# A change to a kernel

A Trainium2 kernel in Tile. Each change is traced through the code before it is run; then its result is given, and at the end why.

## The inputs

From the reference program:

~~~python
D_MODEL = 1024
BATCH = 1
SEQ = 1024
DEPTH = 1
HEAD_DIM = 64
D_MIX = D_MODEL
GDN_HEADS = (D_MIX // 2) // HEAD_DIM
GDN_WIDTH = GDN_HEADS * HEAD_DIM
SWA_Q_HEADS = (D_MIX - GDN_WIDTH) // HEAD_DIM
SWA_KV_HEADS = 2
SWA_GROUP = SWA_Q_HEADS // SWA_KV_HEADS
SWA_WIDTH = SWA_Q_HEADS * HEAD_DIM
SWA_KV_WIDTH = SWA_KV_HEADS * HEAD_DIM
WINDOW = 128
CONV_WIDTH = 4
CHUNK = 64
D_FF = ((8 * D_MODEL // 3 + 255) // 256) * 256
PROJ_WIDTH = 4 * GDN_WIDTH + 2 * GDN_HEADS + SWA_WIDTH + 2 * SWA_KV_WIDTH
EPS = 1e-6
kernel_name = 'hymba_gdn_swa_adaln'
_drawn_inputs = setup_inputs
def setup_inputs(seed: int = 0) -> dict:
    key = jax.random.key(seed)
    ks = jax.random.split(key, 20)
    f32 = jnp.float32
    nrm = lambda k, shape, scale: jax.random.normal(k, shape, f32) * scale
    gain = lambda k, shape: 1.0 + 0.1 * jax.random.normal(k, shape, f32)
    a_init = jax.random.uniform(ks[6], (DEPTH, GDN_HEADS), f32, 1.0, 16.0)
    dt = jnp.exp(jax.random.uniform(ks[7], (DEPTH, GDN_HEADS), f32, np.log(1e-3), np.log(1e-1)))
    return {
        'x': nrm(ks[0], (BATCH, SEQ, D_MODEL), 1.0),
        'c': nrm(ks[1], (BATCH, D_MODEL), 1.0),
        'w_ada': nrm(ks[2], (DEPTH, D_MODEL, 6 * D_MODEL), D_MODEL ** -0.5),
        'b_ada': nrm(ks[3], (DEPTH, 6 * D_MODEL), 0.1),
        'norm1_w': gain(ks[4], (DEPTH, D_MODEL)),
        'w_in': nrm(ks[5], (DEPTH, D_MODEL, PROJ_WIDTH), D_MODEL ** -0.5),
        'conv_w': nrm(ks[8], (DEPTH, CONV_WIDTH, 1, 3 * GDN_WIDTH), CONV_WIDTH ** -0.5),
        'a_log': jnp.log(a_init),
        'dt_bias': dt + jnp.log(-jnp.expm1(-dt)),
        'gdn_norm_w': gain(ks[9], (DEPTH, HEAD_DIM)),
        'q_norm_w': gain(ks[10], (DEPTH, HEAD_DIM)),
        'k_norm_w': gain(ks[11], (DEPTH, HEAD_DIM)),
        'sinks': nrm(ks[12], (DEPTH, SWA_Q_HEADS), 1.0),
        'w_out': nrm(ks[13], (DEPTH, D_MIX, D_MODEL), D_MIX ** -0.5),
        'norm2_w': gain(ks[14], (DEPTH, D_MODEL)),
        'w_gate': nrm(ks[15], (DEPTH, D_MODEL, D_FF), D_MODEL ** -0.5),
        'w_up': nrm(ks[16], (DEPTH, D_MODEL, D_FF), D_MODEL ** -0.5),
        'w_down': nrm(ks[17], (DEPTH, D_FF, D_MODEL), D_FF ** -0.5),
    }
def setup_inputs(seed=0):
    import zlib
    import numpy as np
    out = dict(_drawn_inputs(seed))
    spreads = {}
    factors = {'q_norm_w': 5.361, 'k_norm_w': 5.981, 'sinks': 26.984}
    for name, (base, spread) in spreads.items():
        noise = np.random.default_rng([zlib.crc32(name.encode()), seed]).standard_normal(out[name].shape)
        drawn = base * np.exp(spread * noise) if base else spread * noise
        out[name] = __import__('jax').numpy.asarray(drawn.astype(out[name].dtype))
    for name, factor in factors.items():
        out[name] = (out[name] * factor).astype(out[name].dtype)
    return out
~~~

## The kernel

This version passes the check below. Parts that the changes do not touch are left out, as marked.

~~~python
from contextlib import ExitStack
import concourse.bass as bass
import concourse.tile as tile
from concourse import mybir
from concourse.masks import make_identity
from concourse._compat import with_exitstack
F32 = mybir.dt.float32
F32R = mybir.dt.float32r
BF16 = mybir.dt.bfloat16
I32 = mybir.dt.int32
AF = mybir.ActivationFunctionType
ALU = mybir.AluOpType
AX = mybir.AxisListType
PSUM = bass.MemoryType.PSUM
P = 128
T = 1024
TH = 512
D = 1024
KT = D // P
H = 8
HD = 64
# ... lines 22 to 29 stand in the diff
NSK = 272
@with_exitstack
# ... lines 32 to 45 left out
):
    nc = tc.nc
    pe, dve, act, pool, sp = nc.tensor, nc.vector, nc.scalar, nc.gpsimd, nc.sync
    cp = ctx.enter_context(tc.tile_pool(name="cp", bufs=1))
    wp = ctx.enter_context(tc.tile_pool(name="wp", bufs=2))
    p8 = ctx.enter_context(tc.tile_pool(name="p8", bufs=4))
# ... lines 52 to 58 stand in the diff
        return p4.tile(list(shape), dt, tag="s4" + tag, name=name, bufs=2)
    def t2(name):
# ... lines 61 to 72 stand in the diff
        return bank(t, name)
    def r(ap):
        return ap.bitcast(F32R)
    def bc(ap, shape):
        return ap.broadcast_to(list(shape))
    def half(hf):
        return slice(hf * TH, hf * TH + TH)
    ctx.enter_context(tc.manual_schedule(engines={mybir.EngineType.PE}))
    ident = cp.tile([P, P], F32, name="ident")
# ... lines 82 to 91 left out
    cmask = cp.tile([P, HD], F32, name="cmask")
    pool.memset(cmask, 0.0)
# ... lines 94 to 105 stand in the diff
    sp.dma_start(out=sml, in_=small)
    load_x(0)
    rv = cp.tile([P, 24], F32, name="rv")
    sp.dma_start(out=rv, in_=rowvec.partition_broadcast(P))
    o = 0
    b_ada = sml[:, o:o + 48]; o += 48
    n1w = sml[:, o:o + 8]; o += 8
    n2w = sml[:, o:o + 8]; o += 8
# ... lines 114 to 118 left out
    alog_r = rv[:, 0:8]
    dtb_r = rv[:, 8:16]
    sink_r = rv[:, 16:24]
    def rsqrt(out, x, n, name):
        tmp = cp.tile([P, 3, 32], F32, tag="rsq", name=f"rsq_{name}", bufs=2)
        y, t, hx = (tmp[:, i, 0:n] for i in range(3))
        dve.tensor_scalar(out=y.bitcast(I32), in0=x.bitcast(I32), scalar1=-0.5, scalar2=1597463007.0,
                          op0=ALU.mult, op1=ALU.add)
        dve.tensor_scalar(out=hx, in0=x, scalar1=-0.5, scalar2=None, op0=ALU.mult)
# ... lines 128 to 143 stand in the diff
    def mm3(out, lhs, rhs, first, last):
        pe.matmul(out, lhsT=r(lhs[0]), rhs=r(rhs[0]), start=first, stop=False)
# ... lines 146 to 149 left out
    def unit(ps, w, rhs, nk=KT):
        for k in range(nk):
            mm3(ps, wpart(w, k), rhs(k), k == 0, k == nk - 1)
            if k < nk - 1:
                yield
    def run(gen):
        for _ in gen:
            pass
    modc = cp.tile([P, 48], F32, name="modc")
    a1 = cp.tile([P, KT], F32, name="a1")
    a2 = cp.tile([P, KT], F32, name="a2")
# ... lines 161 to 163 left out
    for g in range(2):
        ps = sm(f"ps_c{g}")
        for i in range(4):
            pe.transpose(out=ps[:, i * P:(i + 1) * P], in_=bc(c_col[:, 4 * g + i:4 * g + i + 1], (P, P)), identity=ident)
        act.activation(out=cb[:, half(g)], in_=ps, func=AF.Copy)
# ... lines 169 to 175 stand in the diff
                                     accum_out=modc[:, u:u + 1])
# ... lines 177 to 194 stand in the diff
        for i in range(4):
            pe.transpose(out=pr[:, i * P:(i + 1) * P], in_=bc(rs[:, i:i + 1], (P, P)), identity=ident)
# ... lines 197 to 215 stand in the diff
            pe.matmul(ps[:, i:i + 1], lhsT=ssum[:, i * P:(i + 1) * P], rhs=ones1, start=True, stop=True)
        rs = rstd(ps, f"n1_{hf}")
        yield
        rows[hf] = rstd_row(rs, f"n1_{hf}", q)
# ... lines 220 to 236 stand in the diff
        tk = slice((i % 4) * P, (i % 4) * P + P)
        mm3(ps[:, 0:NSK], (hi[:, tk], lo[:, tk]), (wk_hi[:, k], wk_lo[:, k]), k == 0, k == KT - 1)
# ... lines 239 to 274 left out
    ZD = tc.dram_tile([4, P, T], F32, name="ZD")
# ... lines 276 to 278 left out
        sp.dma_start(out=ZD[p, :, half(hf)], in_=z)
    qss = {}
    def wquery_evac(p, hf, ps):
        if hf == 0:
            qss[p] = t4(f"qs{p}", tag="c")
# ... lines 284 to 303 stand in the diff
    w8 = p8.tile([P, 2, KT, P], F32, tag="s8", name="w_s2")
    w4 = [t4(f"w_s3{x}", (P, KT, P)) for x in "hl"]
    ktok = t4("ktok", (P, NB, P))
    vs = t4("vs", (P, NB, P))
    ps_u = [bank(t, f"ps_{kind}{p}_0") for t, (kind, p) in zip(("u", "sw", "u", "sw"), START)]
    ps_s = [sm(f"ps_skv{i}", i) for i in range(3)]
    def start_mm(u, k):
        if u < 4:
            mm3(ps_u[u], wpart(wg[u], k), h_hl(0)(k), k == 0, k == KT - 1)
# ... lines 313 to 357 stand in the diff
            skv_mm(ps, i, k)
            if k < KT - 1:
                yield
        skv_out(ps, i)
        yield
    def chain(*gens):
        for g in gens:
            yield from g
    def tok(name):
        return cp.tile([P, H, NB], F32, name=name)
# ... lines 368 to 373 left out
    def token_gen():
        tsc = t4("tsc", (P, 16, H, NB), tag="a")
        xa, eb, ab, ue, ss_, s2, lp, gt = (tsc[:, n] for n in range(8))
        ealog = tsc[:, 8, :, 0]
        grow = tsc[:, 10:14].rearrange("p a h b -> p (a h b)").rearrange("p (a t) -> p a t", a=2)
        dve.tensor_tensor(out=xa, in0=abt[:, :, 0:8].rearrange("p b h -> p h b"),
                          in1=bc(dtb_r.unsqueeze(2), (P, H, NB)), op=ALU.add)
# ... lines 381 to 388 stand in the diff
        dve.reciprocal(out=ss_, in_=ss_)
        dve.tensor_tensor(out=ss_, in0=ss_, in1=ue, op=ALU.mult)
# ... lines 391 to 419 left out
        sp.dma_start(out=Rd, in_=drow[64:128])
# ... lines 421 to 424 left out
    def load_row(q, p, name):
        row = t4(name, tag="e")
# ... lines 427 to 429 left out
    AQ = tc.dram_tile([H, NB, P, 2, HD], F32, name="AQ")
    KD = tc.dram_tile([NB, P, 512], F32, name="KD")
# ... lines 432 to 439 stand in the diff
                pe.transpose(out=ps[:, i * P:(i + 1) * P], in_=src(4 * g + i), identity=ident)
            sq = t2(f"sq_{name}{g}")
# ... lines 442 to 449 stand in the diff
        for g in range(2):
            ps = sm(f"psr_{name}{g}", q[g])
            for i in range(4):
                pe.transpose(out=ps[:, i * P:(i + 1) * P], in_=wide[:, 4 * g + i].rearrange("p j d -> p (j d)"),
                             identity=ident)
# ... lines 455 to 457 left out
    def pair_stats(p):
        kn = kns[p]
        ee = ees[p] = t4(f"ee{p}", (P, 2, NB, HD), tag="a")
# ... lines 461 to 464 left out
        pool.tensor_tensor(out=ee, in0=ee, in1=bc(gtok[:, 2 * p:2 * p + 2].unsqueeze(3), (P, 2, NB, HD)), op=ALU.subtract)
        eef = ee.rearrange("p j b c -> p (j b) c")
# ... lines 467 to 473 stand in the diff
        rsqrt(rn.rearrange("p a b -> p (a b)"), st.rearrange("p a b -> p (a b)"), 32, f"g{p}")
        for j in range(2):
# ... lines 476 to 487 stand in the diff
        scale_rows(kn, rn[:, 0:2], f"k{p}")
# ... lines 489 to 492 left out
    def pair_products(p):
        kn, kb, ee = kns.pop(p), kq.pop(p), ees.pop(p)
# ... lines 495 to 514 left out
        sp.dma_start(out=KQ[:, :, p].rearrange("b s x -> s b x"), in_=kb)
# ... lines 516 to 524 left out
    def solve():
        lanes = [t4(f"lanes{g}", (P, 32, 32), tag="e") for g in range(2)]
        AQv = AQ.rearrange("h b (par g r) x c -> par g (h b) r x c", par=2, g=2)
        for g in range(2):
            for par in range(2):
                sp.dma_start(out=lanes[g][par * 64:par * 64 + 64], in_=AQv[par, g][:, :, par, g * 32:(g + 1) * 32])
# ... lines 531 to 542 stand in the diff
        dve.tensor_copy(out=xn_, in_=lanes[0].rearrange("p a b -> p b a"))
        for g in range(2):
            sp.dma_start(out=XT[:, g], in_=lanes[g])
        sp.dma_start(out=XN, in_=xn_)
    def value_gen(p):
        vt = vts.pop(p)
        bv = t4(f"bv{p}", (P, NB, 2, HD), tag="b")
        for g in range(2):
            pt = sm(f"pt_v{p}{g}")
            for i in range(4):
                b = 4 * g + i
                pe.transpose(out=pt[:, i * P:(i + 1) * P], in_=vt[:, b * P:(b + 1) * P], identity=ident)
            dve.tensor_tensor(out=bv[:, 4 * g:4 * g + 4], in0=pt.rearrange("p (b j d) -> p b j d", b=4, j=2),
                              in1=bc(beta[:, 2 * p:2 * p + 2, 4 * g:4 * g + 4].rearrange("p j b -> p b j").unsqueeze(3),
                                     (P, 4, 2, HD)), op=ALU.mult)
        sp.dma_start(out=BV[:, :, p * P:(p + 1) * P].rearrange("b s x -> s b x"), in_=bv.rearrange("p b j d -> p b (j d)"))
        yield
# ... lines 560 to 562 left out
    def key_gen():
# ... lines 564 to 572 left out
        for v in range(2):
# ... lines 574 to 579 left out
            for g in range(2):
# ... lines 581 to 586 left out
                dve.scalar_tensor_tensor(out=r(ks[v][:, 1, half(g)]), in0=ps, scalar=wqk, in1=ks[v][:, 0, half(g)],
                                         op0=ALU.mult, op1=ALU.subtract)
# ... lines 589 to 628 stand in the diff
        st = cp.tile([P, 2, NB], F32, tag="stq", name=f"stq{p}", bufs=2)
        tok_sumsq(lambda b: q[:, b * P:(b + 1) * P], st, f"sq{p}", (2, 3))
        for j in range(2):
            dve.tensor_scalar(out=st[:, j], in0=st[:, j], scalar1=HD * EPS, scalar2=SLOPE(2 * p + j) ** 2,
                              op0=ALU.add, op1=ALU.mult)
        rn = cp.tile([P, 2, NB], F32, tag="rnq_", name=f"rnq{p}", bufs=2)
        rsqrt(rn.rearrange("p a b -> p (a b)"), st.rearrange("p a b -> p (a b)"), 16, f"s{p}")
        yield
        scale_rows(q, rn, f"s{p}", (2, 3))
        qh, ql = (t4(f"q{x}{p}", tag="d") for x in "hl")
        act.activation(out=r(qh), in_=q, func=AF.Copy)
        pool.tensor_tensor(out=r(ql), in0=q, in1=qh, op=ALU.subtract)
        pool.dma_start(out=QS[0, p], in_=r(qh))
        pool.dma_start(out=QS[1, p], in_=r(ql))
        yield
# ... lines 644 to 650 left out
    slopes = cp.tile([P, H], F32, name="slopes")
# ... lines 652 to 666 stand in the diff
    XTv = XT.rearrange("(q h b) g r c -> q b g r h c", q=2, h=H)
# ... lines 668 to 677 left out
        sp.dma_start(out=aqb, in_=AQ[:, b].rearrange("h p x c -> p h x c"))
# ... lines 679 to 685 left out
        ps = sm(f"psm{b}", 2)
# ... lines 687 to 697 left out
        ps = sm(f"psn{b}", 2)
# ... lines 699 to 711 left out
    def scan_chunk(c):
        b, par = c // 2, c % 2
        if par == 0:
            kvq = p8.tile([P, 4, 512], F32, tag="s8", name=f"kvq{b}")
            sp.dma_start(out=kvq[:, 0], in_=KD[b])
            sp.dma_start(out=kvq[:, 1], in_=BV[b])
# ... lines 718 to 724 stand in the diff
        on = zon[:, 1].rearrange("p a t -> p (a t)")
        rs = slice(par * 64, par * 64 + 64)
        os_ = slice(64 - par * 64, 128 - par * 64)
        s0, s1 = S[c % 2], S[(c + 1) % 2]
        pk = sm(f"pk{c}", 1)
# ... lines 730 to 740 left out
        if c < 15:
# ... lines 742 to 747 left out
            for j in range(2):
                js = slice(j * 64, j * 64 + 64)
# ... lines 750 to 753 left out
        for h in range(H):
            hs = slice(h * HD, h * HD + HD)
            pe.matmul(po[os_, hs], lhsT=aqb[rs, h, 1 - par], rhs=rvt[rs, 1, hs], start=True, stop=True)
# ... lines 757 to 762 stand in the diff
        act.activation(out=sq, in_=on, func=AF.Square)
# ... lines 764 to 772 left out
        dve.tensor_tensor(out=fo, in0=fo, in1=rq, op=ALU.mult)
        on3 = on.rearrange("p (h d) -> p h d", h=H)
        pool.tensor_tensor(out=on3, in0=on3, in1=bc(fo.unsqueeze(2), (P, H, HD)), op=ALU.mult)
        yield
        pt = sm(f"pot{b}", 2)
        for p in range(4):
            pe.transpose(out=pt[:, p * P:(p + 1) * P], in_=on[:, p * P:(p + 1) * P], identity=ident)
        p4_, z4 = (ap.rearrange("p a (s c) -> p a s c", s=2) for ap in (pt.rearrange("p (a t) -> p a t", a=4), z))
        for s in range(2):
            dve.scalar_tensor_tensor(out=z4[:, :, s], in0=p4_[:, :, 1 - s], scalar=gdnw, in1=z4[:, :, s],
# ... lines 783 to 789 stand in the diff
        if g == 0:
            qb = qbt[b] = t4(f"qb{b}", (P, H, P), dt=F32R)
            for x in range(2):
                pool.dma_start(out=qb[x * 64:x * 64 + 64],
                               in_=QS[x, :, :, b * P:(b + 1) * P].rearrange("q (j d) t -> d (q j) t", j=2))
        qb = qbt[b]
        s = sT[b, g] = t4(f"s{b}{g}", (P, 4, 256), tag="c")
        st = cp.tile([P, 6, 4], F32, tag="sst", name=f"sst{b}{g}", bufs=3)
        mx, m, e, nm, den, rec = (st[:, i] for i in range(6))
        for j in range(2):
            if j:
# ... lines 801 to 811 left out
        v2 = lambda a: a.rearrange("p (j i) -> p j i", j=2)
# ... lines 813 to 822 left out
        pool.tensor_tensor(out=s[:, 0:2, 0:nk], in0=s[:, 0:2, 0:nk], in1=bc(rec[:, 0:2].unsqueeze(2), (P, 2, nk)), op=ALU.mult)
# ... lines 824 to 838 stand in the diff
                act.activation(out=pT[:, x], in_=pp, func=AF.Copy)
# ... lines 840 to 863 stand in the diff
        return x1p[dt // 2, hf][:, dt % 2]
    def out_proj(hf):
        for dt in range(KT):
# ... lines 867 to 877 left out
            else:
                sq = t2(f"sqx{hf}{dt}")
                act.activation(out=sq, in_=x, func=AF.Square)
                dve.tensor_tensor(out=ssum2[hf], in0=ssum2[hf], in1=sq, op=ALU.add)
            yield
    def h2_hl(hf):
        return lambda k: (h2[k][0][:, half(hf)], h2[k][1][:, half(hf)])
    def norm2_gen(hf):
        ps = sm(f"ssps2{hf}")
        for i in range(4):
            pe.matmul(ps[:, i:i + 1], lhsT=ssum2[hf][:, i * P:(i + 1) * P], rhs=ones1, start=True, stop=True)
        rs = rstd(ps, f"n2{hf}")
        yield
        row = rstd_row(rs, f"n2{hf}")
        for k in range(KT):
            if h2[k] is None:
                if k < 4:
                    h8 = p8.tile([P, 2, T], F32, tag="s8", name=f"h2_{k}")
# ... lines 896 to 898 left out
            hi, lo = h2_hl(hf)(k)
# ... lines 900 to 935 stand in the diff
        if c % 2 == 0 and b:
            ogen = scan_out(b - 1)
            next(ogen)
# ... lines 939 to 958 stand in the diff
    next(ogen)
# ... lines 960 to 966 stand in the diff
    for _ in range(4):
        next(out1)
    next(n2)
    for _ in range(6):
        next(out1)
# ... lines 972 to 978 stand in the diff
        for f in range(f0, f0 + n):
            w = [wunit(src[f], f"w_{x}{f}") for src, x in ((wgate, "g"), (wup, "u"))]
            if (f - f0) % 2 == 0:
                at = p16.tile([P, 2, 2, T], F32, tag="s16", name=f"act{f}")
            acts[f] = at[:, (f - f0) % 2]
            pss = {}
            if f == 0:
                for i in range(2):
                    pss[i, 0] = dbank(f"ps_{'gu'[i]}{f}_0", ALL, "all")
                    run(unit(pss[i, 0], w[i], h2_hl(0)))
                    next(n2)
                for i in range(2):
                    pss[i, 1] = dbank(f"ps_{'gu'[i]}{f}_1", ALL, "all")
                gens = [unit(pss[i, 1], w[i], h2_hl(1)) for i in range(2)]
                for _ in range(KT):
                    for g in gens:
                        next(g, None)
            else:
                for i in range(2):
                    for hf in range(2):
                        pss[i, hf] = dbank(f"ps_{'gu'[i]}{f}_{hf}", ALL, "all")
                        run(unit(pss[i, hf], w[i], h2_hl(hf)))
# ... lines 1001 to 1015 left out
def kernel(**inputs):
# ... lines 1017 to 1031 left out
    parts = {
        "xT": f["x"][0].T.reshape(KT, P, T),
        "small": _np.concatenate(
            [cols(f["b_ada"][0], 48), cols(f["norm1_w"][0], 8), cols(f["norm2_w"][0], 8), conv,
             two(f["gdn_norm_w"][0]), two(f["q_norm_w"][0]), two(f["k_norm_w"][0]), cols(f["c"][0], 8)], axis=1),
        "rowvec": _np.concatenate([f["a_log"][0], f["dt_bias"][0], f["sinks"][0]]),
        "ada": w_ada.T.reshape(48, P, D),
        "wmain": tiles(_np.concatenate([w_in[:, 512:1024], w_in[:, 0:512], w_in[:, 1024:2048], w_in[:, 2064:2576]], axis=1)),
        "wskv": _np.concatenate([w_in[:, 2576:2832], w_in[:, 2048:2064]], axis=1).reshape(KT, P, NSK).transpose(1, 0, 2),
        "wout": tiles(f["w_out"][0]),
        "wgate": tiles(f["w_gate"][0]),
        "wup": tiles(f["w_up"][0]),
# ... lines 1044 to 1047 left out
    for name, a in parts.items():
        a = _np.ascontiguousarray(a)
        arrays[f"in_{name}_dram"] = a
        args.append(nc.dram_tensor(f"in_{name}_dram", a.shape, _mybir.dt.from_np(a.dtype), kind="ExternalInput").ap())
    args.append(nc.dram_tensor("out_0_dram", (KT, P, T), _mybir.dt.float32, kind="ExternalOutput").ap())
    with _tile.TileContext(nc, schedule_with_timeline_sim=True) as tc:
        tile_hybrid_layer(tc, *args)
    res = _run(nc, [arrays], core_ids=[0])
    y = res.results[0]["out_0_dram"].reshape(D, T)
    return _np.ascontiguousarray(y.T).reshape(1, T, D)
~~~

## The check

Each version is built for the chip and then run in the instruction-level simulator with its race detector on. The run must end, and the outputs must be finite and agree with the reference within bounds. A version can fail by a data race, a semaphore race, a deadlock, NaN or inf, wrong values, a read of memory that it has not written, or a refusal by the build. The simulator fills memory that was never written with NaN and refuses most reads of bytes that still belong to an earlier tile. Tile gives a tile its slot at its first write; tiles of one tag take their slots in the order in which the code first writes them, while other ready work may be reordered; a deadlock over slots is found when the kernel is built.

## Change 1, to the kernel above

~~~diff
--- before.py
+++ after.py
@@ -22,8 +22,12 @@
 NB = T // P
 FF = 2816
 FF_CHUNKS = (6, 6, 6, 4)
-AHEAD = 4
-OUT_FROM = 12
+PRELUDE = ((12, "q2"), (6, "m"), (4, "m"), (4, "m"))
+GATE_HOOKS = 15
+GATE_FILL = 4
+SWA_FROM = 8
+SWA_HOOKS = 35
+OUT_FROM = 31
 EPS = 1e-6
 NEG = -1.0e30
 SMALL = 123
@@ -52,7 +56,7 @@
     p16 = ctx.enter_context(tc.tile_pool(name="p16", bufs=4))
     p4 = ctx.enter_context(tc.tile_pool(name="p4", bufs=6))
     psp = ctx.enter_context(tc.tile_pool(name="psp", bufs=1, space=PSUM))
-    P_BUFS = {"u": 2, "sw": 2, "q0": 1, "q1": 1, "q2": 1, "q3": 1}
+    P_BUFS = {"u": 2, "sw": 2, "q0": 1, "q1": 1, "qq": 2}
     def t4(name, shape=(P, T), tag=None, dt=F32):
         if tag is None:
             return p4.tile(list(shape), dt, tag="s4", name=name)
@@ -61,12 +65,12 @@
         return cp.tile([P, TH], F32, tag="scr", name=name, bufs=3)
     def bank(tag, name):
         return psp.tile([P, TH], F32, tag=tag, name=name, bufs=P_BUFS[tag])
-    cnt = {"sm": 0, "dense": 0, "all": 0}
+    cnt = {"warm": 0, "sm": 0, "dense": 0, "all": 0}
     def sm(name, q=None):
         if q is None:
             q = cnt["sm"] % 4
             cnt["sm"] += 1
-        return bank(f"q{q}", name)
+        return bank(("q0", "q1", "qq", "qq")[q], name)
     def dbank(name, tags=("u", "sw"), key="dense"):
         t = tags[cnt[key] % len(tags)]
         cnt[key] += 1
@@ -94,12 +98,12 @@
     for lo in (0, 64):
         pool.affine_select(out=cmask[lo:lo + 64], in_=cmask[lo:lo + 64], compare_op=ALU.is_ge,
                            fill=NEG, base=0, pattern=[[1, HD]], channel_multiplier=-1)
-    xt = {}
+    xt, done = {}, {}
     def load_x(hf):
         for k in range(KT):
             if k % 2 == 0:
-                xt[k // 2, hf] = t4(f"xt{k}_{hf}", (P, 2, TH), tag="abcd"[2 * hf + k // 4])
-            sp.dma_start(out=xt[k // 2, hf][:, k % 2], in_=xT[k, :, half(hf)])
+                xt[k // 2, hf] = t4(f"xt{k}_{hf}", (P, 2, TH), tag="abad"[2 * hf + k // 4])
+            done["x"] = sp.dma_start(out=xt[k // 2, hf][:, k % 2], in_=xT[k, :, half(hf)])
     def xs(k, hf):
         return xt[k // 2, hf][:, k % 2]
     sml = cp.tile([P, SMALL], F32, name="sml")
@@ -128,16 +132,20 @@
         for i in range(3):
             dve.tensor_tensor(out=t, in0=y, in1=y, op=ALU.mult)
             dve.tensor_tensor(out=t, in0=t, in1=hx, op=ALU.mult)
-            dve.scalar_tensor_tensor(out=(out if i == 2 else y), in0=t, scalar=1.5, in1=y,
-                                     op0=ALU.add, op1=ALU.mult)
+            last = dve.scalar_tensor_tensor(out=(out if i == 2 else y), in0=t, scalar=1.5, in1=y,
+                                            op0=ALU.add, op1=ALU.mult)
+        return last
     def split(hi, lo, src, eng):
         act.activation(out=r(hi), in_=src, func=AF.Copy)
-        eng.tensor_tensor(out=r(lo), in0=src, in1=hi, op=ALU.subtract)
-    def wunit(src, name, kt=KT, eng=None, parts=None):
+        last = eng.tensor_tensor(out=r(lo), in0=src, in1=hi, op=ALU.subtract)
+        if eng is pool:
+            done["pool"] = last
+    def wunit(src, name, kt=KT, eng=None, parts=None, raw=None):
         if parts is None:
             w = wp.tile([P, 2, KT, P], F32, tag="w", name=name)
             parts = w[:, 0], w[:, 1]
-        raw = wp.tile([P, KT, P], F32, tag="wr", name=name + "r")
+        if raw is None:
+            raw = wp.tile([P, KT, P], F32, tag="wr", name=name + "r")
         sp.dma_start(out=raw[:, 0:kt], in_=src)
         split(parts[0][:, 0:kt], parts[1][:, 0:kt], raw[:, 0:kt], eng or pool)
         return parts
@@ -169,7 +177,7 @@
     def load_ada(u, tag=None):
         adat[u] = t4(f"ada{u}", tag=tag)
         sp.dma_start(out=adat[u], in_=ada[u])
-    def mod_col(u, eng=dve):
+    def mod_col(u, eng=dve, bias=True):
         w = adat.pop(u)
         if eng is dve:
             dve.tensor_tensor_reduce(out=w, in0=w, in1=cb, scale=1.0, scalar=0.0, op0=ALU.mult, op1=ALU.add,
@@ -177,18 +185,23 @@
         else:
             eng.tensor_tensor(out=w, in0=w, in1=cb, op=ALU.mult)
             act.activation(out=w, in_=w, func=AF.Copy, accum_out=modc[:, u:u + 1])
-        dve.tensor_tensor(out=modc[:, u:u + 1], in0=modc[:, u:u + 1], in1=b_ada[:, u:u + 1], op=ALU.add)
+        if bias:
+            dve.tensor_tensor(out=modc[:, u:u + 1], in0=modc[:, u:u + 1], in1=b_ada[:, u:u + 1], op=ALU.add)
     ada_next = [16]
     def ada_some(n, tag, eng=dve):
         for u in range(ada_next[0], ada_next[0] + n):
-            load_ada(u, tag)
+            if "kd" in done:
+                with tc.issue_after(done["kd"].ins):
+                    load_ada(u, tag)
+            else:
+                load_ada(u, tag)
             mod_col(u, eng)
         ada_next[0] += n
     def rstd(ps, name):
         ms = cp.tile([P, 4], F32, tag="ms", name=f"ms_{name}", bufs=2)
         dve.tensor_scalar(out=ms, in0=ps[:, 0:4], scalar1=1.0 / D, scalar2=EPS, op0=ALU.mult, op1=ALU.add)
         rs = cp.tile([P, 4], F32, tag="rs", name=f"rs_{name}", bufs=2)
-        rsqrt(rs, ms, 4, name)
+        rstd_done[name] = rsqrt(rs, ms, 4, name)
         return rs
     def rstd_row(rs, name, q=None):
         pr = sm(f"rowps_{name}", q)
@@ -197,19 +210,22 @@
         row = t2(f"row_{name}")
         act.activation(out=row, in_=pr, func=AF.Copy)
         return row
-    rows = {}
+    rows, rstd_done = {}, {}
     ht = [p16.tile([P, 2, 2, T], F32, tag="s16", name=f"h{k}") for k in range(4)]
     def h_hl(hf):
         return lambda k: (ht[k // 2][:, k % 2, 0, half(hf)], ht[k // 2][:, k % 2, 1, half(hf)])
-    def norm1_gen(hf, eng, q):
+    def keep_warm(n):
+        ps = sm(f"warm{cnt['warm']}", 3)
+        cnt["warm"] += 1
+        for _ in range(n):
+            pe.transpose(out=ps[:, 0:P], in_=ident, identity=ident)
+    def norm1_gen(hf, q):
         ssum = t2(f"ssum1_{hf}")
-        for k in range(KT):
-            if k == 0:
-                act.activation(out=ssum, in_=xs(k, hf), func=AF.Square)
-            else:
-                sq = t2(f"sq{k}_{hf}")
-                act.activation(out=sq, in_=xs(k, hf), func=AF.Square)
-                eng.tensor_tensor(out=ssum, in0=ssum, in1=sq, op=ALU.add)
+        act.activation(out=ssum, in_=xs(0, hf), func=AF.Square)
+        for k in range(1, KT):
+            sq = t2(f"sq{k}_{hf}")
+            act.activation(out=sq, in_=xs(k, hf), func=AF.Square)
+            dve.tensor_tensor(out=ssum, in0=ssum, in1=sq, op=ALU.add)
         yield
         ps = sm(f"ssps{hf}", q)
         for i in range(4):
@@ -220,17 +236,17 @@
         yield
     def modulate(hi, lo, out, x, row, a, sh, eng):
         if eng is dve:
-            dve.scalar_tensor_tensor(out=out, in0=x, scalar=a, in1=row, op0=ALU.mult, op1=ALU.mult)
+            done["dve"] = dve.scalar_tensor_tensor(out=out, in0=x, scalar=a, in1=row, op0=ALU.mult, op1=ALU.mult)
             act.activation(out=r(hi), in_=out, func=AF.Identity, bias=sh)
-            dve.scalar_tensor_tensor(out=r(lo), in0=out, scalar=sh, in1=hi, op0=ALU.add, op1=ALU.subtract)
+            done["lo"] = dve.scalar_tensor_tensor(out=r(lo), in0=out, scalar=sh, in1=hi, op0=ALU.add, op1=ALU.subtract)
         else:
-            eng.tensor_tensor(out=out, in0=x, in1=row, op=ALU.mult)
+            done["pool"] = eng.tensor_tensor(out=out, in0=x, in1=row, op=ALU.mult)
             act.activation(out=r(hi), in_=out, func=AF.Identity, scale=a, bias=sh)
             act.activation(out=out, in_=out, func=AF.Identity, scale=a, bias=sh)
-            dve.tensor_tensor(out=r(lo), in0=out, in1=hi, op=ALU.subtract)
+            done["lo"] = dve.tensor_tensor(out=r(lo), in0=out, in1=hi, op=ALU.subtract)
     def modulate1(k, hf, row):
         hi, lo = h_hl(hf)(k)
-        modulate(hi, lo, xs(k, hf), xs(k, hf), row, a1[:, k:k + 1], modc[:, k:k + 1], dve if hf and k % 2 == 0 else pool)
+        modulate(hi, lo, xs(k, hf), xs(k, hf), row, a1[:, k:k + 1], modc[:, k:k + 1], dve if (k % 2 == 0 if hf else k in (0, 1, 2, 7)) else pool)
     ktok, vs, abt = None, None, cp.tile([P, NB, 16], F32, name="abt")
     def skv_mm(ps, i, k):
         hi, lo = h_hl(i // 4)(k)
@@ -284,20 +300,44 @@
         act.activation(out=qss[p][:, half(hf)], in_=ps, func=AF.Copy)
     BASE = {"gk": 0, "gq": 4, "gv": 8, "gz": 12, "sq": 16}
     EVAC = {"gk": key_evac, "gq": query_evac, "gv": value_evac, "gz": gate_evac, "sq": wquery_evac}
-    def proj(kind, p, halves=(0, 1)):
-        w = wunit(wmain[BASE[kind] + p], f"w_{kind}{p}_{halves[0]}")
+    def two_units(kinds, tags):
+        w = [wunit(wmain[BASE[kind] + p], f"w_{kind}{p}") for kind, p in kinds]
+        for hf in range(2):
+            for i, (kind, p) in enumerate(kinds):
+                yield from proj(kind, p, (hf,), w[i], tags)
+    def proj(kind, p, halves=(0, 1), w=None, tags=("u", "sw")):
+        if w is None:
+            w = wunit(wmain[BASE[kind] + p], f"w_{kind}{p}_{halves[0]}")
         for hf in halves:
-            ps = dbank(f"ps_{kind}{p}_{hf}")
+            ps = dbank(f"ps_{kind}{p}_{hf}", tags)
             yield from unit(ps, w, h_hl(hf))
             EVAC[kind](p, hf, ps)
             yield
-    ATAG = "ecdecdee"
-    START = (("gk", 0), ("gq", 0), ("gk", 1), ("gq", 1))
-    wg = [wunit(wmain[0], "w_s0", eng=dve)]
-    load_ada(0, ATAG[0])
-    load_ada(8, ATAG[0])
-    wg.append(wunit(wmain[4], "w_s1"))
-    run(norm1_gen(0, dve, 0))
+    ATAG = ("ee", "cc", "dd", "ee", "cc", "dd", "ee", "cc")
+    START = (("gk", 0), ("gk", 1), ("gq", 0), ("gq", 1))
+    def load_pair(k):
+        for u, tag in zip((k, k + 8), ATAG[k]):
+            load_ada(u, tag)
+    def mod_pair(k):
+        mod_col(8 + k, bias=False)
+        mod_col(k, bias=False)
+        dve.scalar_tensor_tensor(out=a1[:, k:k + 1], in0=modc[:, 8 + k:9 + k], scalar=n1w[:, k:k + 1],
+                                 in1=pre1[:, k:k + 1], op0=ALU.mult, op1=ALU.add)
+        dve.tensor_tensor(out=modc[:, k:k + 1], in0=modc[:, k:k + 1], in1=b_ada[:, k:k + 1], op=ALU.add)
+    pre1 = cp.tile([P, KT], F32, name="pre1")
+    dve.scalar_tensor_tensor(out=pre1, in0=b_ada[:, 8:16], scalar=1.0, in1=n1w, op0=ALU.add, op1=ALU.mult)
+    load_pair(0)
+    wg = [wunit(wmain[0], "w_s0")]
+    wg.append(wunit(wmain[1], "w_s1"))
+    load_pair(1)
+    n1 = norm1_gen(0, 0)
+    next(n1)
+    mod_pair(0)
+    keep_warm(24)
+    next(n1)
+    keep_warm(22)
+    next(n1)
+    keep_warm(24)
     wk_raw = p8.tile([P, KT, NSK], F32, tag="s8", name="wk_raw")
     wk_lo = p8.tile([P, KT, NSK], F32, tag="s8", name="wk_lo")
     wk_hi = p8.tile([P, KT, NSK], F32, tag="s8", name="wk_hi")
@@ -313,45 +353,54 @@
         else:
             for i in range(3):
                 skv_mm(ps_s[i], i, k)
-    have = [0, 1]
+    have = [0]
+    n1 = norm1_gen(1, 3)
+    w_raw = t4("w_s2r", (P, KT, P))
     for k in range(KT):
-        if k == 1:
-            wg.append(wunit(wmain[1], "w_s2", parts=(w8[:, 0], w8[:, 1])))
+        if k + 2 < KT:
+            load_pair(k + 2)
+        if k == 0:
+            sp.dma_start(out=w_raw, in_=wmain[4])
         if k == 2:
             sp.dma_start(out=wk_raw, in_=wskv)
-            split(wk_hi, wk_lo, wk_raw, pool)
-        if k == 3:
-            wg.append(wunit(wmain[5], "w_s3", parts=w4))
-        if k + 1 < KT:
-            load_ada(k + 1, ATAG[k + 1])
-            load_ada(k + 9, ATAG[k + 1])
         if k == 5:
             load_x(1)
-        if k == 6:
-            n1 = norm1_gen(1, pool, 3)
+        if k:
+            with tc.issue_after(done["dve"].ins):
+                mod_pair(k)
+        modulate1(k, 0, rows[0])
+        with tc.issue_after(done["pool"].ins):
+            if k == 0:
+                split(w8[:, 0], w8[:, 1], w_raw, pool)
+                wg.append((w8[:, 0], w8[:, 1]))
+            if k == 1:
+                wg.append(wunit(wmain[5], "w_s3", parts=w4))
+            if k in (3, 4):
+                ks_ = slice(4 * k - 12, 4 * k - 8)
+                split(wk_hi[:, ks_], wk_lo[:, ks_], wk_raw[:, ks_], pool)
+        if k == KT - 1:
             next(n1)
-        mod_col(k)
-        mod_col(8 + k)
-        dve.scalar_tensor_tensor(out=a1[:, k:k + 1], in0=modc[:, 8 + k:9 + k], scalar=1.0, in1=n1w[:, k:k + 1],
-                                 op0=ALU.add, op1=ALU.mult)
-        modulate1(k, 0, rows[0])
-        if k == 7:
             next(n1)
-        for u in range(5):
-            if u in have:
-                start_mm(u, k)
-        new = {2: 2, 4: 4, 5: 3}.get(k)
+        for u in have:
+            start_mm(u, k)
+        if k < 2:
+            keep_warm(8)
+        new = {0: 1, 2: 2, 3: 3, 4: 4}.get(k)
         if new is not None:
             have.append(new)
             for kk in range(k + 1):
                 start_mm(new, kk)
-    run(n1)
+    with tc.issue_after(done["x"].ins):
+        w_2 = [wunit(wmain[2], "w_gk2"), wunit(wmain[6], "w_gq2")]
+    next(n1)
     for u, (kind, p) in enumerate(START):
         EVAC[kind](p, 0, ps_u[u])
+        if u == 1:
+            for k in range(KT):
+                modulate1(k, 1, rows[1])
+            h_done = done["pool"], done["lo"]
     for i in range(3):
         skv_out(ps_s[i], i)
-    for k in range(KT):
-        modulate1(k, 1, rows[1])
     def skv_unit(i):
         ps = dbank(f"ps_skv{i}")
         for k in range(KT):
@@ -381,8 +430,9 @@
         act.activation(out=eb, in_=abt[:, :, 8:16].rearrange("p b h -> p h b"), func=AF.Exp, scale=-1.0)
         dve.tensor_scalar(out=ab, in0=xa, scalar1=-1.0, scalar2=None, op0=ALU.mult)
         dve.tensor_tensor(out=ab, in0=ab, in1=xa, op=ALU.min)
-        act.activation(out=ue, in_=ab, func=AF.Exp)
-        act.activation(out=ealog, in_=alog_r, func=AF.Exp)
+        last = act.activation(out=ue, in_=ab, func=AF.Exp)
+        with tc.issue_after(last.ins):
+            act.activation(out=ealog, in_=alog_r, func=AF.Exp)
         dve.tensor_scalar(out=eb, in0=eb, scalar1=1.0, scalar2=None, op0=ALU.add)
         dve.reciprocal(out=beta, in_=eb)
         dve.tensor_scalar(out=ss_, in0=ue, scalar1=2.0, scalar2=None, op0=ALU.add)
@@ -432,8 +482,7 @@
     BV = tc.dram_tile([NB, P, 512], F32, name="BV")
     KQ = tc.dram_tile([NB, P, 4, 256], F32, name="KQ")
     rnq = cp.tile([P, 4, 2, NB], F32, name="rnq")
-    def tok_sumsq(src, out, name, q=(None, None)):
-        res = []
+    def tok_sumsq(src, out, name, q=(None, None), copy=None):
         for g in range(2):
             ps = sm(f"pst_{name}{g}", q[g])
             for i in range(4):
@@ -442,8 +491,8 @@
             act.activation(out=sq, in_=ps, func=AF.Square)
             dve.tensor_reduce(out=out[:, :, 4 * g:4 * g + 4].rearrange("p j b -> p b j"),
                               in_=sq.rearrange("p (b j d) -> p b j d", b=4, j=2), axis=AX.X, op=ALU.add)
-            res.append(ps)
-        return res
+            if copy is not None:
+                act.activation(out=copy[:, half(g)], in_=ps, func=AF.Copy)
     def scale_rows(x, src, name, q=(None, None)):
         wide = t4(f"wide_{name}", (P, NB, 2, HD), tag="d")
         act.activation(out=wide, in_=bc(src.rearrange("p j b -> p b j").unsqueeze(3), (P, NB, 2, HD)), func=AF.Copy)
@@ -467,7 +516,8 @@
         dve.tensor_tensor(out=eef, in0=eef, in1=bc(cmask.unsqueeze(1), (P, 16, HD)), op=ALU.min)
         act.activation(out=ee, in_=ee, func=AF.Exp)
         st = cp.tile([P, 4, NB], F32, tag="st", name=f"st{p}", bufs=2)
-        pk = tok_sumsq(lambda b: kn[:, b * P:(b + 1) * P], st[:, 0:2], f"k{p}")
+        kd = t4(f"kd{p}", (P, NB, 2, HD), tag="b")
+        tok_sumsq(lambda b: kn[:, b * P:(b + 1) * P], st[:, 0:2], f"k{p}", copy=kd.rearrange("p b j d -> p (b j d)"))
         tok_sumsq(lambda b: kq[p][:, b, 64:192], st[:, 2:4], f"q{p}")
         dve.tensor_scalar(out=st, in0=st, scalar1=EPS, scalar2=None, op0=ALU.add)
         rn = cp.tile([P, 4, NB], F32, tag="rn", name=f"rn{p}", bufs=2)
@@ -476,12 +526,8 @@
             sp.dma_start(out=rnq[j * 64:j * 64 + 64, p], in_=rn[64 - j * 64:128 - j * 64, 2:4])
         fk = cp.tile([P, 2, NB], F32, tag="fk", name=f"fk{p}", bufs=2)
         dve.tensor_tensor(out=fk, in0=rn[:, 0:2], in1=ed[:, 2 * p:2 * p + 2], op=ALU.mult)
-        kd = t4(f"kd{p}", (P, NB, 2, HD), tag="b")
-        for g in range(2):
-            dve.tensor_tensor(out=kd[:, 4 * g:4 * g + 4], in0=pk[g].rearrange("p (b j d) -> p b j d", b=4, j=2),
-                              in1=bc(fk[:, :, 4 * g:4 * g + 4].rearrange("p j b -> p b j").unsqueeze(3), (P, 4, 2, HD)),
-                              op=ALU.mult)
-        sp.dma_start(out=KD[:, :, p * P:(p + 1) * P].rearrange("b s x -> s b x"), in_=kd.rearrange("p b j d -> p b (j d)"))
+        pool.tensor_tensor(out=kd, in0=kd, in1=bc(fk.rearrange("p j b -> p b j").unsqueeze(3), (P, NB, 2, HD)), op=ALU.mult)
+        done["kd"] = sp.dma_start(out=KD[:, :, p * P:(p + 1) * P].rearrange("b s x -> s b x"), in_=kd.rearrange("p b j d -> p b (j d)"))
         return rn
     def pair_rows(p, rn):
         kn = kns[p]
@@ -531,12 +577,12 @@
         tmp = t2("soltmp")
         for i in range(1, 31):
             n = i * (31 - i)
-            for g in range(2):
-                L = lanes[g]
-                tv = tmp[:, 0:n].rearrange("p (k r) -> p k r", k=i)
-                dve.tensor_tensor(out=tv, in0=bc(L[:, i, i + 1:32].unsqueeze(1), (P, i, 31 - i)),
+            tv = [tmp[:, g * 256:g * 256 + n].rearrange("p (k r) -> p k r", k=i) for g in range(2)]
+            for g, L in enumerate(lanes):
+                dve.tensor_tensor(out=tv[g], in0=bc(L[:, i, i + 1:32].unsqueeze(1), (P, i, 31 - i)),
                                   in1=bc(L[:, 0:i, i:i + 1], (P, i, 31 - i)), op=ALU.mult)
-                dve.tensor_tensor(out=L[:, 0:i, i + 1:32], in0=L[:, 0:i, i + 1:32], in1=tv, op=ALU.add)
+            for g, L in enumerate(lanes):
+                dve.tensor_tensor(out=L[:, 0:i, i + 1:32], in0=L[:, 0:i, i + 1:32], in1=tv[g], op=ALU.add)
         for g in range(2):
             dve.memset(lanes[g].rearrange("p a b -> p (a b)")[:, 0:1024:33], 1.0)
         xn_ = t4("xnat", (P, 32, 32), tag="a")
@@ -589,40 +635,29 @@
         yield
     PAIRS = [pair_gen(p) for p in range(4)]
     token, keys = token_gen(), key_gen()
-    dense = chain(skv_unit(3), proj("gk", 2), *(skv_unit(i) for i in range(4, NB)), proj("gk", 0, (1,)), proj("gq", 0, (1,)),
-                  proj("gk", 1, (1,)), proj("gq", 1, (1,)), proj("gq", 2), proj("gk", 3), proj("gq", 3),
-                  proj("gz", 0), proj("gz", 1), *(proj("gv", p) for p in range(4)), proj("gz", 2), proj("gz", 3))
+    dense = chain(skv_unit(3), *(proj(kind, 2, (hf,), w_2[i]) for hf in range(2) for i, kind in enumerate(("gk", "gq"))), *(skv_unit(i) for i in range(4, NB)), proj("gk", 0, (1,)), proj("gq", 0, (1,)),
+                  proj("gk", 1, (1,)), proj("gq", 1, (1,)), proj("gk", 3), proj("gq", 3),
+                  *(proj("gv", p) for p in range(4)), *(proj("sq", p) for p in range(4)), proj("gz", 0, tags=("u",)), proj("gz", 1, tags=("u",)),
+                  two_units((("gz", 2), ("gz", 3)), ("u",)))
     def fill(n):
         for _ in range(n):
             next(dense, None)
     def val(p):
         run(value_gen(p))
-    fill(8 + 16 + 32)
+    for i in range(12):
+        fill(6)
+        with tc.issue_after(h_done[0].ins), tc.issue_after(h_done[1].ins):
+            ada_some(1, "bcde"[2 * i % 4], pool)
+            ada_some(1, "bcde"[(2 * i + 1) % 4])
     next(token)
-    ada_some(2, "b", pool)
-    for n, visit in ((16, token), (4, token), (4, PAIRS[0]), (12, PAIRS[0]), (4, PAIRS[1]), (8, PAIRS[0]), (4, PAIRS[1]),
-                     (8, PAIRS[1]), (4, PAIRS[2]), (12, PAIRS[2]), (8, PAIRS[2]), (8, PAIRS[3]), (12, PAIRS[3]),
-                     (8, PAIRS[3])):
+    p0, p1, p2, p3 = PAIRS
+    for n, visit in ((16, token), (4, token), (4, p2), (8, p0), (12, p2), (8, p0), (6, p2), (4, p1), (4, p0), (12, p1),
+                     (8, p3), (6, p1), (10, p3), (12, p3)):
         fill(n)
-        next(visit)
-        if visit is not token:
-            ada_some(2, "b", pool)
-    solve()
-    while ada_next[0] < 48:
-        ada_some(1, "b", pool)
-    dve.scalar_tensor_tensor(out=a2, in0=modc[:, 32:40], scalar=1.0, in1=n2w, op0=ALU.add, op1=ALU.mult)
-    fill(24)
-    val(0)
-    fill(16)
-    val(1)
-    next(keys)
-    fill(16)
-    val(2)
-    next(keys)
-    fill(16)
-    val(3)
-    next(keys)
-    fill(99)
+        with tc.high_priority():
+            next(visit)
+    with tc.high_priority():
+        solve()
     QS = tc.dram_tile([2, 4, P, T], F32R, name="QS")
     def wquery_gen(p):
         q = qss.pop(p)
@@ -652,15 +687,26 @@
     for g in range(2):
         for n in range(4):
             pool.memset(slopes[:, 4 * g + n:4 * g + n + 1], SLOPE(4 * g + 2 * (n % 2) + n // 2))
+    queries = [wquery_gen(p) for p in range(4)]
+    q0, q1, q2, q3 = queries
+    values = [value_gen(p) for p in range(4)]
+    v0, v1, v2, v3 = values
+    for n, visit in ((2, v0), (2, keys), (2, v1), (6, v2), (2, keys), (6, v3), (4, keys), (6, q0), (12, q0), (4, q1), (12, q1),
+                     (4, q2)):
+        fill(n)
+        next(visit)
+        if visit is v3:
+            ada_some(8, "b", pool)
+    dve.scalar_tensor_tensor(out=a2, in0=modc[:, 32:40], scalar=1.0, in1=n2w, op0=ALU.add, op1=ALU.mult)
     mixed = {}
     def mixed_tile(grp, hf):
         if (grp, hf) not in mixed:
             mixed[grp, hf] = p16.tile([P, 4, 2, TH], F32, tag="s16", name=f"mix{grp}_{hf}")
         return mixed[grp, hf]
-    def put_mixed(grp, b, src, eng):
+    def put_mixed(grp, b, src, eng, blks=slice(0, 4)):
         m = mixed_tile(grp, b // 4)
         bs = slice((b % 4) * P, (b % 4) * P + P)
-        split(m[:, :, 0, bs], m[:, :, 1, bs], src, eng)
+        split(m[:, blks, 0, bs], m[:, blks, 1, bs], src, eng)
     S = [cp.tile([P, 4, P], F32, name=f"S{i}") for i in range(2)]
     for s_ in S:
         pool.memset(s_, 0.0)
@@ -718,7 +764,6 @@
             kqb = kvq[:, 2:4].rearrange("p a (i x) -> p (a i) x", i=2)
             sp.dma_start(out=kqb, in_=KQ[b])
             zon = t4(f"zon{b}", (P, 2, 4, P), tag="e")
-            sp.dma_start(out=zon[:, 0], in_=ZD[:, :, b * P:(b + 1) * P].rearrange("q p t -> p q t"))
             blk[b] = kvq, kqb, zon, sm(f"po{b}", 0)
         aqb, tx = mg[b]
         kv, kqb, zon, po = blk[b]
@@ -757,6 +802,7 @@
         yield
     def scan_out(b):
         zon, po = blk.pop(b)[2:4]
+        sp.dma_start(out=zon[:, 0], in_=ZD[:, :, b * P:(b + 1) * P].rearrange("q p t -> p q t"))
         z, on = zon[:, 0], zon[:, 1].rearrange("p a t -> p (a t)")
         dve.tensor_tensor(out=on, in0=on, in1=po, op=ALU.add)
         sq = t2(f"sqo{b}")
@@ -783,7 +829,7 @@
                                      op0=ALU.mult, op1=ALU.mult)
         put_mixed(0, b, z, pool)
         yield
-    qbt, sT, pso = {}, {}, {}
+    qbt, sT = {}, {}
     def swa_a(b, g):
         nk = P if b == 0 else 2 * P
         k0 = 0 if b == 0 else (b - 1) * P
@@ -824,15 +870,12 @@
         for n in (2, 3):
             act.activation(out=s[:, n, 0:nk], in_=s[:, n, 0:nk], func=AF.Copy, scale=rec[:, n:n + 1])
         yield
-    def swa_b(b, g):
-        nx = 1 if b == 0 else 2
-        blk0 = 0 if b == 0 else b - 1
+    pTs = {}
+    def swa_t(b, g):
         s = sT.pop((b, g))
-        if g == 0:
-            pso[b] = sm(f"psO{b}", 3)
-        pT = t4(f"pT{b}{g}", (P, 2, 4, P), tag="d")
-        for x in range(nx):
-            pp = bank("sw", f"psT{b}{g}{x}").rearrange("p (n q) -> p n q", n=4)
+        pT = pTs[b, g] = t4(f"pT{b}{g}", (P, 2, 4, P), tag="d")
+        for x in range(1 if b == 0 else 2):
+            pp = sm(f"psT{b}{g}{x}", 2).rearrange("p (n q) -> p n q", n=4)
             for n in range(4):
                 pe.transpose(out=pp[:, n], in_=s[:, n, x * P:(x + 1) * P], identity=ident)
             if x == 0:
@@ -840,24 +883,28 @@
             else:
                 dve.tensor_copy(out=pT[:, x], in_=pp)
             yield
+    def swa_o(b, g):
+        nx = 1 if b == 0 else 2
+        blk0 = 0 if b == 0 else b - 1
+        pT = pTs.pop((b, g))
+        ps = sm(f"psO{b}{g}", 2)
         for j in range(2):
             js = slice(j * 64, j * 64 + 64)
             for x in range(nx):
-                pe.matmul(pso[b][js, g * 256:(g + 1) * 256], lhsT=vs[:, blk0 + x, g * HD:(g + 1) * HD],
+                pe.matmul(ps[js, 0:256], lhsT=vs[:, blk0 + x, g * HD:(g + 1) * HD],
                           rhs=pT[:, x, 2 * j:2 * j + 2], start=(x == 0), stop=(x == nx - 1))
-        if g == 1:
-            put_mixed(1, b, pso.pop(b).rearrange("p (a t) -> p a t", a=4), dve)
+        put_mixed(1, b, ps[:, 0:256].rearrange("p (a t) -> p a t", a=2), dve, slice(2 * g, 2 * g + 2))
         yield
     mg = {}
     def swa_gen():
         seq = [(b, g) for b in range(NB) for g in range(2)]
-        before = None
-        for u in seq:
-            yield from swa_a(*u)
-            if before:
-                yield from before
-            before = swa_b(*u)
-        yield from before
+        for i in range(len(seq) + 2):
+            if i < len(seq):
+                yield from swa_a(*seq[i])
+            if i >= 2:
+                yield from swa_o(*seq[i - 2])
+            if 1 <= i <= len(seq):
+                yield from swa_t(*seq[i - 1])
     x1p, ssum2 = {}, {}
     h2 = [None] * KT
     def x1(dt, hf):
@@ -900,36 +947,18 @@
             a, sh = a2[:, k:k + 1], modc[:, 24 + k:25 + k]
             modulate(hi, lo, t2(f"xn2_{hf}{k}"), x1(k, hf), row, a, sh, (dve, pool)[k % 2])
         yield
-    sq = chain(*(proj("sq", p) for p in range(4)))
-    queries = [wquery_gen(p) for p in range(4)]
     swa, out0 = swa_gen(), out_proj(0)
-    pending = []
-    def small():
-        if pending:
-            next(pending[0], None)
-            pending.pop(0)
+    paced = {"swa": 0, "out": 0}
+    def pace(name, gen, n):
+        while paced[name] < n:
+            next(gen, None)
+            paced[name] += 1
     first = merge(0)
-    for _ in range(3):
-        next(first)
-    visits = {8: 0, 12: 0, 24: 1, 28: 1, 40: 2, 44: 2, 56: 3, 60: 3}
-    n_sq = n_swa = 0
-    def sq_fill(n):
-        nonlocal n_sq
-        for _ in range(n):
-            if n_sq < 64:
-                next(sq)
-                n_sq += 1
-                if n_sq >= 16 and (n_sq - 16) in SQ_VISITS:
-                    next(queries[SQ_VISITS[n_sq - 16]])
-    def swa_fill(n):
-        nonlocal n_swa
-        while n_swa < n and n_swa < 5 * 16:
-            next(swa, None)
-            n_swa += 1
-    SQ_VISITS = {4: 0, 16: 0, 20: 1, 32: 1, 36: 2, 48: 2}
+    for n, visit in PRELUDE:
+        fill(n)
+        next({"m": first, "q2": q2, "q3": q3}[visit])
     for c in range(2 * NB):
         b = c // 2
-        pieces = []
         if c % 2 == 0 and b + 1 < NB:
             mgen = merge(b + 1)
             next(mgen)
@@ -939,20 +968,16 @@
         hooks = scan_chunk(c)
         for hook in range(3):
             next(hooks)
-            if c < AHEAD:
-                sq_fill(-(-64 // (3 * AHEAD)))
-            else:
-                if c == AHEAD and hook == 0:
-                    next(queries[3])
-                if c == AHEAD and hook == 2:
-                    next(queries[3])
-                swa_fill(80 * (3 * (c - AHEAD) + hook - 2) // (3 * (16 - AHEAD) - 2))
-                if c >= OUT_FROM:
-                    for _ in range(2):
-                        next(out0, None)
+            at = 3 * c + hook
+            if at < GATE_HOOKS:
+                fill(GATE_FILL)
+            if at in (1, 4):
+                next(q3)
+            pace("swa", swa, 80 * (at - SWA_FROM) // SWA_HOOKS)
+            pace("out", out0, 2 * (at - OUT_FROM))
             if c % 2 == 1 and b + 1 < NB and hook < 2:
                 next(mgen)
-            if c % 2 == 0 and b and hook == 2:
+            if c % 2 == 1 and b and hook == 0:
                 next(ogen)
     run(hooks)
     ogen = scan_out(NB - 1)
@@ -960,7 +985,6 @@
     for _ in range(3):
         next(out0, None)
     next(ogen)
-    swa_fill(99)
     run(swa)
     run(out0)
     out1, n2 = out_proj(1), norm2_gen(0)
@@ -972,7 +996,7 @@
     next(n2)
     run(out1)
     n2 = norm2_gen(1)
-    ALL = ("u", "sw", "q0", "q1", "u", "sw", "q2", "q3")
+    ALL = ("u", "sw", "q0", "q1", "u", "sw", "qq", "qq")
     acts = {}
     f0 = 0
     for ci, n in enumerate(FF_CHUNKS):
~~~

### Trace

1. The hunks, in the diff's order.
- Constants: `AHEAD` goes; `PRELUDE`, `GATE_HOOKS = 15`, `GATE_FILL = 4`, `SWA_FROM`, `SWA_HOOKS` and `OUT_FROM = 31` arrive.
- PSUM tags: `q2` and `q3` merge into `qq` with 2 bufs.
- x tiles: tags "abcd" become "abad". A `done` dict holds instructions for `issue_after`.
- `rsqrt` returns `last`; `split` records pool work; `wunit` takes `raw`.
- Ada: `bias` flag, `issue_after` on loads; `rstd_done`, `keep_warm`, `norm1_gen` without `eng`.
- `modulate` records instructions. `two_units` is new, `proj` takes `w` and `tags`, and the start-up is re-paired.
- Start loop: new order of units, weight loads and modulation.
- Token: one ordering edge. `tok_sumsq` copies through ACT; `kd` is scaled on pool from SBUF. `solve` splits `soltmp` into two halves.
- `dense` now holds sq and gz as well; visits are reordered. Values, keys and the first queries share one visit list, with `fill` steps between.
- `put_mixed` takes `blks`. The ZD load moves from `scan_chunk` to `scan_out`. `swa_b` splits into `swa_t` and `swa_o`.
- The main loop paces by hook; `ALL` uses `qq`.

2. PSUM total. Banks: u 2, sw 2, q0 1, q1 1, qq 2, which is 8 banks of 2 KiB. The Trainium skill gives PSUM 8 banks per partition, so the space closes exactly.

3. `keep_warm` writes `ps[:, 0:P]` in a qq bank and nobody reads it. Its input is `ident`. Does a bank stay held? Its last accessor is the last transpose, so release needs only PE. Closed by `pe.transpose(out=ps[:, 0:P], in_=ident, identity=ident)`.

4. The first-half start. After k = 0, `have` is [0, 1]; after k = 2 unit 2 joins, after 3 unit 3, after 4 unit 4. Is every weight appended before use? `wg[2]` is appended at k = 0 and `wg[3]` at k = 1, and catch-up runs `range(k + 1)`. wk columns: `ks_` at k = 3 is slice(0, 4), at k = 4 slice(4, 8). Unit 4 catches up at k = 4 using 0..4, after both splits. All eight are written.

START is now gk0, gk1, gq0, gq1 and weights are wmain 0, 1, 4, 5. With BASE gk 0 and gq 4 these agree. The second load of `xt`, tag a, needs the first-half a tiles free; load_x(1) comes at k = 5, when chunks 0..3 have been modulated, and its second half on tag d shares with ada tags. No cycle shows in the printed lines.

5. `pre1` = (b_ada + 1) * n1w, then a1 = raw * n1w + pre1. This equals (raw + b + 1) * n1w, so the algebra holds, and b_ada is added to the shift column afterwards. `modc` column 8 + k is left without its bias; a1 was its reader in the removed lines, and no other printed reader appears.

6. `solve`: n = i * (31 - i) peaks at i = 15 or 16 with 240. Offset 256 + 240 = 496, below 512. The two lanes use disjoint parts.

7. `kd` on pool: operands `kd` and `fk` are both SBUF, which pool may read; the PSUM read is done by ACT. Legal, and it is written by `act.activation(out=copy[:, half(g)], ...)` for both g.

8. `swa_o` writes `ps[js, 0:256]` for j = 0, 1, so all 128 partitions of the columns read. `put_mixed` takes blks 0:2 or 2:4, two tiles of 128 columns; shapes match. At i the order is a(i), o(i-2), t(i-1); pTs for i-2 was filled on the previous trip. Closed by `if i >= 2`.

9. The moved ZD load needs its writer traced. The writer is `sp.dma_start(out=ZD[p, :, half(hf)], in_=z)` in the gate evacuation, driven only by `dense`. Steps per item: `unit` yields 7 times and `proj` once more after `EVAC`, so 8 per half; `skv_unit` also takes 8.
- skv 3: 8. gk2/gq2: 40. skv 4..7: 72.
- second halves of gk0, gq0, gk1, gq1: 104. gk3, gq3: 136.
- four gv: 200. four sq: 264.
- gz0: 280. gz1: 296.
- `two_units`: gz2 half 0 at 304, gz3 half 0 at 312, gz2 half 1 at 320, gz3 half 1 at 328.

10. The steps taken. `for i in range(12): fill(6)` gives 72. The first visit list sums 16+4+4+8+12+8+6+4+4+12+8+6+10+12 = 114, so 186. The second list sums 2+2+2+6+2+6+4+6+12+4+12+4 = 62, so 248. Checks on its consumers: v3 comes at 206 with gv3 done at 200; the first q0 at 216 with sq0 done at 216; q1 at 232; q2 at 248. These all fit, which supports the count. PRELUDE adds 26, so 274 at c = 0.

11. The main loop. Each hook with at < 15 fills 4. c = 0 covers at 0..2, c = 1 covers at 3..5, so 24 more: 298 when c = 2 begins. There `if c % 2 == 0 and b:` holds with b = 1, and `ogen = scan_out(b - 1)` followed by `next(ogen)` runs before any hook of c = 2.

The first statement after the pop in scan_out(0) is `sp.dma_start(out=zon[:, 0], in_=ZD[:, :, b * P:(b + 1) * P]...)`. It names all four q planes, tokens 0..127, in half 0. ZD[0] and ZD[1] are written (280, 296). ZD[2] half 0 is emitted at step 304 and ZD[3] half 0 at step 312, both later in program order. Does a hidden yield delay the load? The load precedes the omitted lines 764 to 772, so none can.

12. Could Tile order the later write before the read? Dependencies follow traced accesses: the read comes first, so the later write waits for it as write-after-read. Nothing makes the load wait for gz2 and gz3. The first load therefore fetches half of `zon[:, 0]` from DRAM that nothing has written.

The consumer sits in the second part of scan_out, run at c = 3 hook 0, after the fill of at = 9, where the count is 314. By then the planes are written, but the copy in `zon` was taken earlier and is not refreshed. scan_out(1) comes at c = 4 with 298 + 24 = 322, past 312, so its half-0 planes exist; scan_out(4), at c = 10, comes after 328. Only block 0 is hit.

13. Effect: the `scalar_tensor_tensor` multiplies into `z4[:, :, s]`, so planes 2 and 3 of block 0 carry the simulator's NaN fill towards the mixed tile. The read of unwritten DRAM is met first and NaN would be its consequence.

14. Weighing. Slots, banks, operands and weight order closed where printed; slot cycles over the p4 tags cannot be fully formed from the omitted lines. The ZD read is certain on every schedule, since trace order fixes it. The forecast is a read of never-written memory at the first `scan_out`, with NaN as the other way it might be reported.

Verdict before the run: it reads memory that it has not written, or goes out of bounds (chance of passing: 4 in 100).

### Result

The version produced NaN or inf.

~~~text
NonfiniteError: ZD_137 has 32768 nan elements, 50%
~~~

## Trying a fix

Step 11 found it: `scan_out(0)` loads ZD before gz2 and gz3 write half 0. Block 0's view holds 4 x 128 x 128 = 65536 elements, and planes 2 and 3 are the message's 32768, or 50%. The load must follow step 312; behind the yield, the count is 314.

~~~diff
--- before.py
+++ after.py
@@ -803,5 +803,4 @@
     def scan_out(b):
         zon, po = blk.pop(b)[2:4]
-        sp.dma_start(out=zon[:, 0], in_=ZD[:, :, b * P:(b + 1) * P].rearrange("q p t -> p q t"))
         z, on = zon[:, 0], zon[:, 1].rearrange("p a t -> p (a t)")
         dve.tensor_tensor(out=on, in0=on, in1=po, op=ALU.add)
@@ -821,4 +820,5 @@
         pool.tensor_tensor(out=on3, in0=on3, in1=bc(fo.unsqueeze(2), (P, H, HD)), op=ALU.mult)
         yield
+        sp.dma_start(out=zon[:, 0], in_=ZD[:, :, b * P:(b + 1) * P].rearrange("q p t -> p q t"))
         pt = sm(f"pot{b}", 2)
         for p in range(4):
~~~

Block 0's load now follows `fill` at hook 9, count 314 against the needed 312. Later blocks have more room, and half 1 is complete at 328 of 334. The load still precedes the multiply into `z4`. The new risk is a slot cycle: `zon0` now waits for gz3, whose left-out `z` tile likely uses the small scratch tag. If it used tag "e", the build would deadlock. No tile or byte is added, so a pass is the likelier outcome. Chance of passing: 84 in 100.

The patched version passed the check.

The pass confirms that block 0's planes are written before they are loaded, and that no slot cycle forms; it was not run on a chip. The tag of the left-out `z` tile was a guess. The patch cures the fault. At least 14 more `dense` steps before c = 2, for instance in `PRELUDE`, are another place to mend, untested.

## Why change 1 failed

Tile takes dependencies from program order, so a load must follow its writer there. When the load comes first, dependency tracking makes the later write wait for it, never the reverse. Before change 1, `fill(99)` drained every gate projection before the scan. A chip would be harmed too, since the code fixes that order and block 0 would take whatever the DRAM held.

The trace in hindsight. The trace found the cause; the run reported it as NaN, which step 14 kept as the other wording, while its forecast put a never-written read first. Steps 9 to 11 decided it: their counts recount correctly, and so does the 314 of step 12, on which the repair rests.

Step 1 is false in "`dense` now holds sq and gz as well": gz was already in `dense`; only sq is new, and gz moved last. It is also false that `OUT_FROM = 31` arrives as new: the name stood at 12.

Step 14 left slot cycles over the p4 tags open, because they rested on left-out lines. The patched version was built and ran to the end, so none formed there, and the values past this load agreed with the reference.

To carry over. When a change moves a producer into a paced generator, or moves the load of what it writes, count the steps up to each load and compare with the step that issues the last write to the bytes that the load names. Block 0's load needs only half 0 of each plane, so 312 is its bound, not 328.
